# A change to a kernel

A Trainium2 kernel in Tile for eight cores. Each change is traced through the code before it is run; then its result is given, and at the end why.

## The inputs

From the reference program:

~~~python
D_MODEL = 1024
BATCH = 1
SEQ = 512
DEPTH = 1
DA_HEADS = 8
DA_HEAD_DIM = 64
DA_V_DIM = 2 * DA_HEAD_DIM
DA_QK = DA_HEADS * 2 * DA_HEAD_DIM
DA_WIDTH = DA_HEADS * DA_V_DIM
DN_HEADS = 8
DN_KEY_DIM = 128
DN_VAL_DIM = 128
DN_QK = DN_HEADS * DN_KEY_DIM
DN_WIDTH = DN_HEADS * DN_VAL_DIM
DN_CONV = 4
DN_CHUNK = 64
MEM_LEN = 256
CA_HEADS = 4
CA_HEAD_DIM = 256
CA_WIDTH = CA_HEADS * CA_HEAD_DIM
N_BRANCH = 3
BRANCH_WIDTH = 1024
D_FF = 4 * D_MODEL
REL_BUCKETS = 32
REL_MAX_EXACT = 16
REL_MAX_DIST = 128
Q_BLOCK = 128
EPS = 1e-6
IN_SPLITS = (DA_QK, DA_QK, DA_WIDTH,
             DN_QK, DN_QK, DN_WIDTH, DN_WIDTH,
             DN_HEADS, DN_HEADS,
             CA_WIDTH,
             N_BRANCH * D_MODEL)
IN_WIDTH = sum(IN_SPLITS)
SPLIT_IDX = tuple(int(i) for i in np.cumsum(IN_SPLITS)[:-1])
kernel_name = "hybrid_diffattn_gdn_memxattn_gated_merge"
_drawn_inputs = setup_float32
def setup_float32(seed: int = 0) -> dict:
    key = jax.random.key(0)
    ks = jax.random.split(key, 24)
    nrm = jax.random.normal
    f32 = jnp.float32
    return {
        "x": nrm(ks[0], (BATCH, SEQ, D_MODEL), f32),
        "mem": nrm(ks[1], (BATCH, MEM_LEN, D_MODEL), f32),
        "rel_bias": 0.5 * nrm(ks[2], (REL_BUCKETS, DA_HEADS), f32),
        "w_in": nrm(ks[3], (DEPTH, D_MODEL, IN_WIDTH), f32) * D_MODEL ** -0.5,
        "conv_w": nrm(ks[4], (DEPTH, DN_CONV, 2 * DN_QK + DN_WIDTH), f32) * DN_CONV ** -0.5,
        "dn_a_log": jnp.log(jax.random.uniform(ks[5], (DEPTH, DN_HEADS), f32, 1.0, 16.0)),
        "dn_dt_bias": 0.1 * nrm(ks[6], (DEPTH, DN_HEADS), f32),
        "dn_norm_g": 1.0 + 0.1 * nrm(ks[7], (DEPTH, DN_VAL_DIM), f32),
        "da_lambda": 0.1 * nrm(ks[8], (DEPTH, 4, DA_HEAD_DIM), f32),
        "da_subln_g": 1.0 + 0.1 * nrm(ks[9], (DEPTH, DA_V_DIM), f32),
        "mem_norm_g": 1.0 + 0.1 * nrm(ks[10], (DEPTH, D_MODEL), f32),
        "w_mem_kv": nrm(ks[11], (DEPTH, D_MODEL, 2 * CA_WIDTH), f32) * D_MODEL ** -0.5,
        "w_branch": nrm(ks[12], (DEPTH, N_BRANCH, BRANCH_WIDTH, D_MODEL), f32) * BRANCH_WIDTH ** -0.5,
        "w_out": nrm(ks[13], (DEPTH, D_MODEL, D_MODEL), f32) * D_MODEL ** -0.5,
        "ln_mix_pre": 1.0 + 0.1 * nrm(ks[14], (DEPTH, D_MODEL), f32),
        "ln_mix_post": 1.0 + 0.1 * nrm(ks[15], (DEPTH, D_MODEL), f32),
        "ln_ff_pre": 1.0 + 0.1 * nrm(ks[16], (DEPTH, D_MODEL), f32),
        "ln_ff_post": 1.0 + 0.1 * nrm(ks[17], (DEPTH, D_MODEL), f32),
        "w_ff1": nrm(ks[18], (DEPTH, D_MODEL, D_FF), f32) * D_MODEL ** -0.5,
        "w_ff2": nrm(ks[19], (DEPTH, D_FF, D_MODEL), f32) * D_FF ** -0.5,
    }
def setup_float32(seed=0):
    import zlib
    import numpy as np
    out = dict(_drawn_inputs(seed))
    spreads = {}
    factors = {'dn_dt_bias': 36.675,
     'mem_norm_g': 4.746,
     'dn_a_log': 3.177,
     'dn_norm_g': 4.55,
     'da_subln_g': 2.768}
    for name, (base, spread) in spreads.items():
        noise = np.random.default_rng([zlib.crc32(name.encode()), seed]).standard_normal(out[name].shape)
        drawn = base * np.exp(spread * noise) if base else spread * noise
        out[name] = __import__('jax').numpy.asarray(drawn.astype(out[name].dtype))
    for name, factor in factors.items():
        out[name] = (out[name] * factor).astype(out[name].dtype)
    return out
def setup_inputs():
    return {k: jnp.asarray(v).astype(jnp.bfloat16) for k, v in setup_float32(0).items()}
~~~

## The kernel

This version passes the check below. Parts that the changes do not touch are left out, as marked.

~~~python
import math
from contextlib import ExitStack
import numpy as np
import ml_dtypes
import concourse.bass as bass
from concourse import mybir
F32 = mybir.dt.float32
BF = mybir.dt.bfloat16
AF = mybir.ActivationFunctionType
OP = mybir.AluOpType
AX = mybir.AxisListType
ALL8 = ("core_a", "core_b", "hbm")
GROUP = [list(range(8))]
EPS = 1e-6
START_WARM = 40
WARM = 52
NEG = -1e30
SYNC = mybir.DependencyInfo(mybir.DependencyClass.Sync, mybir.DependencyReason.DATA)
LEVELS = (1, 2, 4, 8, 16, 32, 64)
def input_shard_spec():
    return {
        "rel_bias": (None, ALL8),
        "dn_a_log": (None, ALL8),
        "dn_dt_bias": (None, ALL8),
        "w_ff1": (None, None, ALL8),
    }
def _bucket_of(dist):
    d = np.maximum(dist, 1).astype(np.float32)
    large = 16 + (np.log(d / np.float32(16)) / np.float32(np.log(8.0)) * np.float32(16)).astype(np.int32)
    large = np.minimum(large, 31)
    return np.where(dist < 16, dist, large)
def _consts():
    bf = ml_dtypes.bfloat16
    ident = np.eye(128, dtype=np.float32)
# ... lines 35 to 55 left out
def kernel(tc, ins, outs):
    nc = tc.nc
    V, S, G, PE, SP = nc.vector, nc.scalar, nc.gpsimd, nc.tensor, nc.sync
# ... lines 59 to 65 left out
    with ExitStack() as ctx:
        wp = ctx.enter_context(tc.tile_pool(name="wp", bufs=1))
        tp = ctx.enter_context(tc.tile_pool(name="tp", bufs=2))
        PSUM = bass.MemoryType.PSUM
        ps = ctx.enter_context(tc.tile_pool(name="ps", bufs=1, space=PSUM))
        p1 = ExitStack()
        sb = p1.enter_context(tc.tile_pool(name="sb", bufs=1))
        def W(shape, name, dt=BF, tag=None):
            return wp.tile(shape, dt, name=name, tag=tag or name)
        def B(shape, name, dt=BF):
            return sb.tile(shape, dt, name=name, tag=name)
        cnt = [0]
        def T(shape, name, dt=F32, bufs=2):
            cnt[0] += 1
            return tp.tile(shape, dt, name=f"{name}_{cnt[0]}", tag=name, bufs=bufs)
        NB = {"pd": 3, "pa": 2, "pw": 1, "pc": 1, "pg": 1}
        def P(shape, dt=F32, tag="pd"):
            cnt[0] += 1
            return ps.tile(shape, dt, name=f"{tag}_{cnt[0]}", tag=tag, bufs=NB[tag])
        ident = W([128, 128], "ident")
        S.dma_start(out=ident[:], in_=ident_d[:, :])
        rows_a = W([8, 128], "rows_a")
        S.dma_start(out=rows_a[:, :], in_=ins["ln_mix_pre"][0].rearrange("(k p) -> k p", p=128))
# ... lines 89 to 92 left out
        w_in = ins["w_in"][0].rearrange("(k p) n -> p k n", p=128)
        def load_cols(name, off, tag, n=128, mult=128):
            t = W([128, 8, n], name, tag=tag)
            SP.dma_start(out=t[:], in_=w_in[:, :, bass.ds(pid * mult + off, n)])
            return t
# ... lines 98 to 108 left out
        G.dma_start(out=oh[:], in_=oh_d[:, :])
        rel33 = W([33, 1], "rel33")
        V.memset(rel33[32:33, :], 1.0)
        G.dma_start(out=rel33[0:32, :], in_=ins["rel_bias"][:, :])
        G.dma_start(out=rows[0:8, :], in_=ins["mem_norm_g"][0].rearrange("(k p) -> k p", p=128))
        G.dma_start(out=rows[8:16, :], in_=ins["ln_ff_pre"][0].rearrange("(k p) -> k p", p=128))
        G.dma_start(out=rows[16:17, :], in_=ins["da_subln_g"][:, :])
        G.dma_start(out=rows[17:18, :], in_=ins["dn_norm_g"][:, :])
        G.dma_start(out=rows[30:38, :], in_=ins["ln_mix_post"][0].rearrange("(k p) -> k p", p=128))
        G.dma_start(out=rows[38:46, :], in_=ins["ln_ff_post"][0].rearrange("(k p) -> k p", p=128))
        alog = B([128, 1], "alog")
        G.dma_start(out=alog[:], in_=ins["dn_a_log"][0].partition_broadcast(128))
        dtb = B([128, 1], "dtb")
        G.dma_start(out=dtb[:], in_=ins["dn_dt_bias"][0].partition_broadcast(128))
        upper = B([128, 128], "upper", F32)
        G.dma_start(out=upper[:], in_=upper_d[:, :])
        pack = W([128, 10 * 128], "pack")
        G.dma_start(out=pack[:], in_=pack_d[:, :])
        lamv = W([128, 256], "lamv")
        G.dma_start(out=lamv[:], in_=ins["da_lambda"][0].flatten().partition_broadcast(128))
# ... lines 129 to 144 left out
        wbr = ins["w_branch"][0].rearrange("i (k p) n -> i p k n", p=128)
        w_br = [None, None, None]
        ts = [W([128, 2, 1024], f"w_bra{k}", tag=f"b{k}") for k in range(4)]
        for k in range(4):
# ... lines 149 to 155 left out
        for k in range(8):
            t = W([128, 1024], f"w_brb{k}", tag=f"s{4 + k}")
            SP.dma_start(out=t[:], in_=wbr[1, :, k, :])
            w_br[1].append(t[:])
        w_out = W([128, 8, 1024], "w_out")
        w_ov = ins["w_out"][0].rearrange("(k p) n -> p k n", p=128)
# ... lines 162 to 167 left out
        S.preload_act_table_set("natural_log_exp_and_others")
        def warm(after, n):
            with tc.issue_after(after.ins):
                for _ in range(n):
                    PE.matmul(warm_ps[0][:, 0:128], lhsT=onesb[:], rhs=onesb[:], start=True, stop=True)
        mhalf = W([128, 8], "mhalf", F32)
        V.memset(mhalf[:], -0.5)
        epsb = W([128, 3], "epsb", F32)
        V.memset(epsb[:, 2:3], math.log(EPS))
        V.memset(epsb[:, 0:1], EPS)
        V.memset(epsb[:, 1:2], 4 * EPS)
        ones32 = B([128, 128], "ones32", F32)
        V.memset(ones32[:], 1.0)
        onesb = W([128, 128], "onesb")
        V.memset(onesb[:], 1.0)
        warm_ps = [P([128, 512], tag="pc")]
        for _ in range(START_WARM):
            PE.matmul(warm_ps[0][:, 0:128], lhsT=onesb[:], rhs=onesb[:], start=True, stop=True)
        def rsqrt(out, in_, scale, eps, n, tag="rsq_d"):
            t = T([128, 8], tag)
            V.tensor_scalar(out=t[:, 0:n], in0=in_, scalar1=float(scale), scalar2=float(eps), op0=OP.mult, op1=OP.add)
            return G.tensor_tensor(out=out, in0=t[:, 0:n], in1=mhalf[:, 0:n], op=OP.pow)
        def rsqrt_act(out, in_, scale, bias):
            S.activation(out=out, in_=in_, func=AF.Ln, scale=float(scale), bias=bias)
            return S.activation(out=out, in_=out, func=AF.Exp, scale=-0.5)
        pca_ps = P([128, 8], BF, tag="pa")
        PE.transpose(pca_ps[:, :], rows_a[:, :], ident[0:8, 0:8])
        pca = W([128, 8], "pca", F32)
        V.tensor_copy(out=pca[:], in_=pca_ps[:, :])
        ssx = W([128, 4], "ssx", F32)
        rx = W([128, 4], "rx", F32)
        xn = x_sb
        xT = [W([128, 512], f"xT{k}") for k in range(8)]
        trs = [P([128, 2, 512], BF, tag="pd" if k < 3 else "pg") for k in range(4)]
        for t in range(4):
            junk = T([128, 1024], "junk", BF)
            if t % 2 == 0:
                S.activation(out=junk[:], in_=x_sb[t][:], func=AF.Square, accum_out=ssx[:, t:t + 1])
            else:
                V.scalar_tensor_tensor(out=junk[:], in0=x_sb[t][:], scalar=1.0, in1=x_sb[t][:], op0=OP.mult,
                                       op1=OP.mult, accum_out=ssx[:, t:t + 1])
            rsqrt_act(rx[:, t:t + 1], ssx[:, t:t + 1], 1.0 / 1024, epsb[:, 0:1])
            V.tensor_scalar(out=xn[t][:], in0=x_sb[t][:], scalar1=rx[:, t:t + 1], scalar2=None, op0=OP.mult)
            for k in range(8):
                PE.transpose(trs[k // 2][:, k % 2, t * 128:(t + 1) * 128], xn[t][:, k * 128:(k + 1) * 128], ident[:])
        urow = W([1, 640], "urow")
        pr = P([128, 512], tag="pw")
        PE.matmul(pr[0:1, :], lhsT=rel33[:], rhs=oh[:, 0:512], start=True, stop=True)
        S.activation(out=urow[:, 0:512], in_=pr[0:1, :], func=AF.Copy)
        pr = P([128, 128], tag="pa")
        PE.matmul(pr[0:1, :], lhsT=rel33[:], rhs=oh[:, 512:640], start=True, stop=True)
        S.activation(out=urow[:, 512:640], in_=pr[0:1, :], func=AF.Copy)
        R = W([128, 512], "R")
        ua = urow[:]
        toep = bass.AP(tensor=ua.tensor, offset=ua.offset, ap=[[ua.ap[0][0], 1], [1, 128], [1, 512]])
        G.dma_start(out=R[:], in_=toep)
        for k in range(8):
            if k % 2 == 0:
                vx = V.tensor_scalar(out=xT[k][:], in0=trs[k // 2][:, 0, :], scalar1=pca[:, k:k + 1], scalar2=None,
                                     op0=OP.mult)
            else:
                sx = S.activation(out=xT[k][:], in_=trs[k // 2][:, 1, :], func=AF.Copy, scale=pca[:, k:k + 1])
        def proj(w, lo=0, tag="pg", inst=False):
            p = P([128, 512], tag=tag)
            for k in range(8):
                i = PE.matmul(p[:], lhsT=w[:, k, lo:lo + 128], rhs=xT[k][:], start=k == 0, stop=k == 7)
            return (p, i) if inst else p
        late_start = ExitStack()
        late_start.enter_context(tc.issue_after(vx.ins))
        late_start.enter_context(tc.issue_after(sx.ins))
        pcb_ps = P([128, 64], BF, tag="pa")
        PE.transpose(pcb_ps[:, 0:46], rows[:, :], ident[0:46, 0:46])
        pcb = W([128, 46], "pcb", F32)
        V.tensor_copy(out=pcb[:], in_=pcb_ps[:, 0:46])
        V.tensor_copy(out=wtm[:, :, 256:257], in_=wba[:, :, bass.ds(pidv, 1)])
        V.tensor_copy(out=wtm[:, :, 257:258], in_=wba[:, :, bass.ds(pidv + 8, 1)])
# ... lines 244 to 254 left out
        S.activation(out=xc[0][:, 3:515], in_=p[:], func=AF.Copy)
# ... lines 256 to 265 left out
        V.tensor_scalar(out=ba[:, 1, :], in0=ba[:, 1, :], scalar1=dtb[:, 0:1], scalar2=None, op0=OP.add)
        absba = B([128, 8], "absba", F32)
        baf = ba[:].rearrange("p a b -> p (a b)")
        V.scalar_tensor_tensor(out=absba[:], in0=baf, scalar=-1.0, in1=baf, op0=OP.mult, op1=OP.max)
        ealog = B([128, 1], "ealog", F32)
        S.activation(out=ealog[:], in_=alog[:], func=AF.Exp)
        eba = B([128, 8], "eba", F32)
        S.activation(out=eba[:], in_=absba[:], func=AF.Exp, scale=-1.0)
        lnba = B([128, 8], "lnba", F32)
        lni = S.activation(out=lnba[:], in_=eba[:], func=AF.Ln, bias=1.0)
        with tc.issue_after(lni.ins):
            S.preload_act_table_set("exp_and_others")
        lnb = B([128, 4], "lnb", F32)
        V.scalar_tensor_tensor(out=lnb[:], in0=ba[:, 0, :], scalar=0.0, in1=lnba[:, 0:4], op0=OP.min, op1=OP.subtract)
        g = B([128, 4], "g", F32)
        V.scalar_tensor_tensor(out=g[:], in0=ba[:, 1, :], scalar=0.0, in1=lnba[:, 4:8], op0=OP.max, op1=OP.add)
        V.tensor_scalar(out=g[:], in0=g[:], scalar1=ealog[:, 0:1], scalar2=-1.0, op0=OP.mult, op1=OP.mult)
        late_start.close()
        p, pqi = proj(w_q, tag="pd", inst=True)
        vz = S.activation(out=xc[1][:, 3:515], in_=p[:], func=AF.Copy)
        gp = P([128, 16])
        PE.matmul(gp[:, 0:4], lhsT=upper[:], rhs=g[:], start=True, stop=True)
        PE.matmul(gp[:, 4:8], lhsT=ones32[:], rhs=g[:], start=True, stop=True)
        gcl = B([128, 8], "gcl", F32)
        V.tensor_copy(out=gcl[:], in_=gp[:, 0:8])
        gcol, glast = gcl[:, 0:4], gcl[:, 4:8]
        sc_in = B([128, 16], "sc_in", F32)
        V.tensor_copy(out=sc_in[:, 0:8], in_=gcl[:])
        V.tensor_tensor(out=sc_in[:, 8:12], in0=glast, in1=gcol, op=OP.subtract)
        V.tensor_tensor(out=sc_in[:, 12:16], in0=gcol, in1=lnb[:], op=OP.add)
        sce = B([128, 20], "sce", F32)
        S.activation(out=sce[:, 0:16], in_=sc_in[:], func=AF.Exp)
        S.activation(out=sce[:, 16:20], in_=lnb[:], func=AF.Exp)
        e_g, e_last, e_tail, e_bg, beta = (sce[:, 4 * i:4 * i + 4] for i in range(5))
        ngcol = B([128, 4], "ngcol", F32)
        V.tensor_scalar(out=ngcol[:], in0=gcol, scalar1=-1.0, scalar2=None, op0=OP.mult)
        gbc = B([128, 4, 128], "gbc", F32)
        G.tensor_copy(out=gbc[:], in_=g[:].unsqueeze(2).to_broadcast([128, 4, 128]))
# ... lines 304 to 307 left out
        gl = B([128, 4, 128], "gl", F32)
        V.tensor_tensor(out=gl[:], in0=gr[:], in1=mask_l.unsqueeze(1).to_broadcast([128, 4, 128]), op=OP.add)
        V.tensor_tensor(out=ga[:], in0=gr[:], in1=mask_a.unsqueeze(1).to_broadcast([128, 4, 128]), op=OP.add)
        e1, e3 = ga, gl
        def bc(a):
            return a.unsqueeze(2).to_broadcast([128, 4, 128])
        hi = []
        def conv(s):
            p = P([128, 4, 128])
            for t in range(4):
                for j in range(4):
                    PE.matmul(p[:, t, :], lhsT=xc[s][:, t * 128 + j:t * 128 + j + 128], rhs=dg[s][:, j, :],
                              start=j == 0, stop=j == 3)
            th = T([128, 4, 128], "th")
            S.activation(out=th[:], in_=p[:], func=AF.Tanh, scale=0.5)
            h = B([128, 4, 128], f"h{s}")
            hi.append(V.scalar_tensor_tensor(out=h[:], in0=th[:], scalar=1.0, in1=p[:], op0=OP.add, op1=OP.mult))
            return h
        rqk = B([128, 2, 4], "rqk", F32)
        ssqk = B([128, 2, 4], "ssqk", F32)
        def l2hat(h, i):
            sqt = T([128, 4, 128], "sqt", bufs=1)
            if i == 0:
                V.tensor_tensor(out=sqt[:], in0=h[:], in1=h[:], op=OP.mult)
                V.tensor_reduce(out=ssqk[:, i, :], in_=sqt[:], axis=AX.X, op=OP.add)
            else:
                for c in range(4):
                    S.activation(out=sqt[:, c, :], in_=h[:, c, :], func=AF.Square, accum_out=ssqk[:, i, c:c + 1])
            pw = rsqrt(rqk[:, i, :], ssqk[:, i, :], 1.0 if i == 0 else 128.0, 4 * EPS if i == 0 else 512 * EPS, 4)
            return pw
        def hat(h, i):
            ht = B([128, 4, 128], f"hat{i}")
            V.tensor_tensor(out=ht[:], in0=h[:], in1=bc(rqk[:, i, :]), op=OP.mult)
            return ht
        def tr4(src, name, eng):
            p = P([128, 4, 128], BF)
            for c in range(4):
                PE.transpose(p[:, c, :], src[:, c, :], ident[:])
            o = B([128, 4, 128], name)
            if eng == 0:
                V.tensor_copy(out=o[:], in_=p[:])
            else:
                S.activation(out=o[:], in_=p[:], func=AF.Copy)
            return o
        hk = conv(0)
        for c in range(4):
            S.activation(out=e3[:, c, :], in_=gl[:, c, :], func=AF.Exp, scale=-1.0, bias=sc_in[:, 12 + c:13 + c])
        l2hat(hk, 0)
        khat = hat(hk, 0)
        p = proj(w_v, tag="pg")
        S.activation(out=xc[2][:, 3:515], in_=p[:], func=AF.Copy)
        hq = conv(1)
        pw = l2hat(hq, 1)
        ssm = W([128, 2], "ssm", F32)
        rm = W([128, 2], "rm", F32)
        mn = mem_sb
        for t in range(2):
            junk = T([128, 1024], "junk", BF)
            S.activation(out=junk[:], in_=mem_sb[t][:], func=AF.Square, accum_out=ssm[:, t:t + 1])
        rsqrt(rm[:], ssm[:], 1.0 / 1024, EPS, 2, "rsq_m")
        kT = tr4(khat, "kT", 0)
        p = P([128, 4, 128])
# ... lines 370 to 372 left out
        V.scalar_tensor_tensor(out=negL[:], in0=p[:], scalar=-1.0, in1=e3[:], op0=OP.mult, op1=OP.mult)
        xi = []
        XX = [B([128, 2, 2, 128], f"XX{h}") for h in range(2)]
        def x_init():
            idb = ident[:].unsqueeze(1).to_broadcast([128, 2, 128])
            for hh in range(2):
                p = P([128, 2, 128])
                for c in range(2):
                    PE.matmul(p[:, c, :], lhsT=nls[0][:, hh * 2 + c, :], rhs=ident[:], start=True, stop=True)
                V.tensor_tensor(out=XX[hh][:, 0], in0=p[:], in1=idb, op=OP.add)
                xi.append(V.tensor_tensor(out=XX[hh][:, 1], in0=nls[0][:, hh * 2:hh * 2 + 2, :], in1=idb, op=OP.add))
        nls = []
        for li in range(len(LEVELS)):
            t = B([128, 4, 128], f"nl{li}")
            with tc.issue_after(pw.ins):
                nli = (V if li < 3 else G).tensor_tensor(out=t[:], in0=negL[:],
                                                         in1=lvm[li].unsqueeze(1).to_broadcast([128, 4, 128]), op=OP.mult)
            if li == 1:
                x_init()
            nls.append(t)
        def part(ap, s, odd):
            return ap.rearrange("p c (b two s) -> p (c b) two s", two=2, s=s)[:, :, odd, :]
        def level(li):
            s = LEVELS[li]
            nb = 64 // s
# ... lines 398 to 422 left out
        V.tensor_scalar(out=nbg[:], in0=e_bg, scalar1=-1.0, scalar2=None, op0=OP.mult)
        hb = B([128, 4], "hb", F32)
        V.tensor_scalar(out=hb[:], in0=beta, scalar1=0.5, scalar2=None, op0=OP.mult)
# ... lines 426 to 431 left out
        G.tensor_tensor(out=qd[:], in0=qhat[:], in1=bc(e_g), op=OP.mult)
        vk = B([128, 4, 256], "vk")
        with tc.issue_after(nli.ins):
            G.tensor_tensor(out=vk[:, :, 128:256], in0=khat[:], in1=bc(nbg[:]), op=OP.mult)
            G.tensor_tensor(out=vk[:, :, 0:128], in0=hv[:], in1=bc(hb[:]), op=OP.mult)
        kt = B([128, 4, 128], "kt")
        with tc.issue_after(nli.ins):
            G.tensor_tensor(out=kt[:], in0=khat[:], in1=bc(e_tail), op=OP.mult)
        qT = tr4(qhat, "qT", 1)
# ... lines 441 to 444 left out
        V.tensor_tensor(out=aT[:], in0=p[:], in1=e1[:], op=OP.mult)
# ... lines 446 to 448 left out
        thz = T([128, 4, 128], "th")
        S.activation(out=thz[:], in_=zf[:], func=AF.Tanh, scale=0.5)
        sz = B([128, 4, 128], "sz", F32)
        G.tensor_tensor(out=thz[:], in0=thz[:], in1=zf[:], op=OP.mult)
        G.tensor_tensor(out=sz[:], in0=thz[:], in1=zf[:], op=OP.add)
        level(6)
        last_act = []
        gth = [W([128, 512], f"gth{i}") for i in range(3)]
        def gate(i, tag):
            p = proj(w_g[i], tag=tag)
            last_act.append(S.activation(out=gth[i][:], in_=p[:], func=AF.Tanh, scale=0.5))
        uw = B([128, 4, 256], "uw")
        for hh in range(2):
# ... lines 462 to 464 left out
            if hh == 0:
                V.tensor_copy(out=uw[:, 0:2, :], in_=p[:])
            else:
                S.activation(out=uw[:, 2:4, :], in_=p[:], func=AF.Copy)
        sbf = [B([128, 128], f"sbf{c}") for c in range(3)]
        sf = B([128, 128], "sf", F32)
        sp0 = P([128, 128])
        PE.matmul(sp0[:], lhsT=kt[:, 0, :], rhs=uw[:, 0, 0:128], start=True, stop=True)
        V.tensor_copy(out=sbf[0][:], in_=sp0[:])
        V.tensor_copy(out=sf[:], in_=sp0[:])
# ... lines 475 to 477 left out
        amT = B([128, 2, 128], "amT")
        S.activation(out=amT[:], in_=am[:], func=AF.Copy)
        for c in (1, 2):
            p = P([128, 128])
            PE.matmul(p[:], lhsT=kt[:, c, :], rhs=uw[:, c, 0:128], start=True, stop=False)
            PE.matmul(p[:], lhsT=amT[:, c - 1, :], rhs=sbf[c - 1][:], start=False, stop=True)
            V.scalar_tensor_tensor(out=sbf[c][:], in0=sf[:], scalar=e_last[:, c:c + 1], in1=p[:], op0=OP.mult, op1=OP.add)
            if c < 2:
                V.scalar_tensor_tensor(out=sf[:], in0=sf[:], scalar=e_last[:, c:c + 1], in1=p[:], op0=OP.mult, op1=OP.add)
        gate(0, "pg")
        qe = P([128, 3, 128])
        for c in (1, 2, 3):
            PE.matmul(qe[:, c - 1, :], lhsT=uw[:, c, 128:256], rhs=aT[:, c, :], start=True, stop=True)
        qeT = B([128, 3, 128], "qeT")
        V.tensor_tensor(out=qeT[:], in0=qe[:], in1=qdT[:, 1:4, :], op=OP.add)
        ybT = W([128, 512], "ybT")
        sso = W([128, 4], "sso", F32)
        ro = B([128, 4], "ro", F32)
        gdn = B([128, 1], "gdn", F32)
        V.tensor_scalar(out=gdn[:], in0=pcb[:, 17:18], scalar1=0.5, scalar2=None, op0=OP.mult)
        po = P([128, 4, 128])
        for c in range(4):
            PE.matmul(po[:, c, :], lhsT=aT[:, c, :], rhs=uw[:, c, 0:128], start=True, stop=c == 0)
            if c > 0:
                PE.matmul(po[:, c, :], lhsT=qeT[:, c - 1, :], rhs=sbf[c - 1][:], start=False, stop=True)
        for c in range(4):
            jk = T([128, 128], "jk", BF)
            S.activation(out=jk[:], in_=po[:, c, :], func=AF.Square, accum_out=sso[:, c:c + 1])
        oz32 = T([128, 4, 128], "sqt", bufs=1)
        V.tensor_tensor(out=oz32[:], in0=po[:], in1=sz[:], op=OP.mult)
        rsqrt(ro[:], sso[:], 1.0 / 128, EPS, 4)
        oz = sb.tile([128, 4, 128], BF, name="oz", tag="hat1")
        V.tensor_tensor(out=oz[:], in0=oz32[:], in1=bc(ro[:]), op=OP.mult)
        gate(1, "pd")
        pt = P([128, 4, 128], BF)
        for c in range(4):
            PE.transpose(pt[:, c, :], oz[:, c, :], ident[:])
        S.activation(out=ybT[:], in_=pt[:].rearrange("p a b -> p (a b)"), func=AF.Copy, scale=gdn[:, 0:1])
        p1.close()
        late = ctx.enter_context(tc.tile_pool(name="late", bufs=1, reuse_waits="tile"))
        late_tiles = [late.tile([128, 2, 1024], BF, name=f"w2e{i}", tag=f"w2e{i}") for i in range(8)]
        ordered = tc.issue_after(hi[1].ins)
        ordered.__enter__()
        lam_t = T([128, 128], "lam_t", bufs=1)
        lam_s = W([128, 2], "lam_s", F32)
        V.tensor_tensor(out=lam_t[:].rearrange("p (a b) -> p a b", a=2),
                        in0=lamv[:].rearrange("p (a c b) -> p a c b", a=2, c=2)[:, :, 0, :],
                        in1=lamv[:].rearrange("p (a c b) -> p a c b", a=2, c=2)[:, :, 1, :], op=OP.mult)
        V.tensor_reduce(out=lam_s[:], in_=lam_t[:].rearrange("p (a b) -> p a b", a=2), axis=AX.X, op=OP.add)
        lam_e = W([128, 2], "lam_e", F32)
        S.activation(out=lam_e[:], in_=lam_s[:], func=AF.Exp)
        lam_neg = W([128, 1], "lam_neg", F32)
        V.scalar_tensor_tensor(out=lam_neg[:], in0=lam_e[:, 1:2], scalar=-0.2, in1=lam_e[:, 0:1], op0=OP.add,
                               op1=OP.subtract)
        ordered.__exit__(None, None, None)
        qz = W([128, 2, 512], "qz")
        V.memset(qz[:], 0.0)
        p = proj(w_daq, tag="pa")
        S.activation(out=qz[0:64, 0, :], in_=p[0:64, :], func=AF.Copy)
        S.activation(out=qz[64:128, 1, :], in_=p[64:128, :], func=AF.Copy)
        kda = W([128, 512], "kda")
        p = proj(w_dak, tag="pa")
        S.activation(out=kda[:], in_=p[:], func=AF.Copy)
        yaT = W([128, 512], "yaT")
        gsub = W([128, 1], "gsub", F32)
        V.tensor_scalar(out=gsub[:], in0=pcb[:, 16:17], scalar1=0.8, scalar2=None, op0=OP.mult)
        ssa = W([128, 4], "ssa", F32)
        ra = W([128, 4], "ra", F32)
        for qb in (3, 2, 1, 0):
            kc = (qb + 1) * 128
            pps, sms = [], []
            for m in range(2):
                sp_ = P([128, 512], tag="pa")
                PE.matmul(sp_[:, 0:kc], lhsT=qz[:, m, qb * 128:(qb + 1) * 128], rhs=kda[:, 0:kc], start=True, stop=False)
                lo = max(kc - 256, 0)
                PE.matmul(sp_[:, lo:kc], lhsT=anti, rhs=R[:, 512 - kc + lo:512], start=False, stop=True)
                mx = T([128, 1], f"mx{m}")
                V.tensor_reduce(out=mx[:], in_=sp_[:, 0:kc], axis=AX.X, op=OP.max)
                V.tensor_scalar(out=mx[:], in0=mx[:], scalar1=-0.125, scalar2=None, op0=OP.mult)
                pp = T([128, 512], f"pp{m}", BF)
                sm = T([128, 1], f"sm{m}")
                last_act.append(S.activation(out=pp[:, 0:kc], in_=sp_[:, 0:kc], func=AF.Exp, scale=0.125, bias=mx[:],
                                             accum_out=sm[:]))
                pps.append(pp)
                sms.append(sm)
            c1 = T([128, 1], "c1")
            V.reciprocal(out=c1[:], in_=sms[1][:])
            V.scalar_tensor_tensor(out=c1[:], in0=c1[:], scalar=lam_neg[:, 0:1], in1=sms[0][:], op0=OP.mult, op1=OP.mult)
            z2 = T([128, 1], "z2")
            V.scalar_tensor_tensor(out=z2[:], in0=sms[0][:], scalar=EPS, in1=sms[0][:], op0=OP.mult, op1=OP.mult)
            ww = T([128, 512], "ww", BF)
            V.scalar_tensor_tensor(out=ww[:, 0:kc], in0=pps[1][:, 0:kc], scalar=c1[:], in1=pps[0][:, 0:kc], op0=OP.mult,
                                   op1=OP.add)
            work = P([128, 512], tag="pw")
            pt = work[:, 0:256].bitcast(BF)
            for kb in range(qb + 1):
                PE.transpose(pt[:, kb * 128:(kb + 1) * 128], ww[:, kb * 128:(kb + 1) * 128], ident[:])
            wTd = T([128, 512], "wTd", BF)
            V.tensor_copy(out=wTd[:, 0:kc], in_=pt[:, 0:kc])
            po = work[:, 256:384]
            for kb in range(qb + 1):
                PE.matmul(po, lhsT=wTd[:, kb * 128:(kb + 1) * 128], rhs=vda[:, kb, :], start=kb == 0, stop=kb == qb)
            jk = T([128, 128], "jka", BF)
            S.activation(out=jk[:], in_=po, func=AF.Square, accum_out=ssa[:, qb:qb + 1])
            V.scalar_tensor_tensor(out=z2[:], in0=ssa[:, qb:qb + 1], scalar=1.0 / 128, in1=z2[:], op0=OP.mult, op1=OP.add)
            G.tensor_tensor(out=ra[:, qb:qb + 1], in0=z2[:], in1=mhalf[:, 0:1], op=OP.pow)
            on = T([128, 128], "on", BF)
            V.tensor_scalar(out=on[:], in0=po, scalar1=ra[:, qb:qb + 1], scalar2=None, op0=OP.mult)
            pt = work[:, 384:448].bitcast(BF)
            PE.transpose(pt, on[:], ident[:])
            yai = S.activation(out=yaT[:, qb * 128:(qb + 1) * 128], in_=pt, func=AF.Copy, scale=gsub[:, 0:1])
        for t in range(2):
            V.tensor_scalar(out=mn[t][:], in0=mem_sb[t][:], scalar1=rm[:, t:t + 1], scalar2=None, op0=OP.mult)
        mT = W([128, 8, 256], "mT", tag="q3")
        for kk in range(2):
            tr = P([128, 4, 256], BF, tag="pc")
            for j in range(4):
                for t in range(2):
                    k = kk * 4 + j
                    PE.transpose(tr[:, j, t * 128:(t + 1) * 128], mn[t][:, k * 128:(k + 1) * 128], ident[:])
            for j in range(4):
                k = kk * 4 + j
                S.activation(out=mT[:, k, :], in_=tr[:, j, :], func=AF.Copy, scale=pcb[:, k:k + 1])
        mkT = W([128, 2, 256], "mkT")
        p = P([128, 2, 256], tag="pc")
        for j in range(2):
            for k in range(8):
                PE.matmul(p[:, j, :], lhsT=w_mk[:, k, j * 128:(j + 1) * 128], rhs=mT[:, k, :], start=k == 0, stop=k == 7)
        S.activation(out=mkT[:], in_=p[:], func=AF.Copy)
        mv = W([128, 2, 128], "mv")
        p = P([128, 2, 128], tag="pc")
        for j in range(2):
            for k in range(8):
                PE.matmul(p[:, j, :], lhsT=mT[:, k, j * 128:(j + 1) * 128], rhs=w_mv[:, k, :], start=k == 0, stop=k == 7)
        S.activation(out=mv[:], in_=p[:], func=AF.Copy)
        cqT = [W([128, 512], f"cqT{j}") for j in range(2)]
        for j in range(2):
            p = proj(w_cq, j * 128)
            S.activation(out=cqT[j][:], in_=p[:], func=AF.Copy)
        pn = W([128, 4, 256], "pn")
        for tt in range(2):
            p = P([128, 2, 256], tag="pc" if tt == 0 else "pd")
            for j in range(2):
                t = tt * 2 + j
                for kd in range(2):
                    PE.matmul(p[:, j, :], lhsT=cqT[kd][:, t * 128:(t + 1) * 128], rhs=mkT[:, kd, :], start=kd == 0,
                              stop=kd == 1)
            mx = T([128, 2], "mxc")
            V.tensor_reduce(out=mx[:], in_=p[:], axis=AX.X, op=OP.max)
            V.tensor_scalar(out=mx[:], in0=mx[:], scalar1=-0.0625, scalar2=None, op0=OP.mult)
            sm = T([128, 2], "smc")
            pc = T([128, 2, 256], "pc", BF, bufs=1)
            for j in range(2):
                last_act.append(S.activation(out=pc[:, j, :], in_=p[:, j, :], func=AF.Exp, scale=0.0625,
                                             bias=mx[:, j:j + 1], accum_out=sm[:, j:j + 1]))
            V.reciprocal(out=sm[:], in_=sm[:])
            for j in range(2):
                V.tensor_scalar(out=pn[:, tt * 2 + j, :], in0=pc[:, j, :], scalar1=sm[:, j:j + 1], scalar2=None, op0=OP.mult)
        gate(2, "pg")
        pt = P([128, 2, 512], BF, tag="pc")
        for mb in range(2):
            for t in range(4):
                PE.transpose(pt[:, mb, t * 128:(t + 1) * 128], pn[:, t, mb * 128:(mb + 1) * 128], ident[:])
        pcT = W([128, 2, 512], "pcT")
        V.tensor_copy(out=pcT[:, 0], in_=pt[:, 0])
        S.activation(out=pcT[:, 1], in_=pt[:, 1], func=AF.Copy)
        p = P([128, 512], tag="pc")
        for mb in range(2):
            PE.matmul(p[:], lhsT=mv[:, mb, :], rhs=pcT[:, mb, :], start=mb == 0, stop=mb == 1)
        ycT = W([128, 512], "ycT")
        yci = S.activation(out=ycT[:], in_=p[:], func=AF.Copy)
        w1 = [W([128, 512], f"w1_{k}", tag=f"xT{k}") for k in range(8)]
        w2 = [late_tiles[0:4], late_tiles[4:8], [W([128, 2, 1024], f"w2b{k}", tag=f"b{k}") for k in range(4)],
              [W([128, 2, 1024], f"w2q{k}", tag=f"q{k}") for k in range(4)]]
        w2v = ins["w_ff2"][0].rearrange("(r m p) n -> m p r n", p=128, m=4)
        w1v = ins["w_ff1"][0].rearrange("(k p) n -> k p n", p=128)
        paced = []
        def load_w2(i, after=None, js=range(4)):
            for j in js:
                d = SP.dma_start(out=w2[i][j][:], in_=w2v[i, :, 2 * j:2 * j + 2, :])
                first = paced[-2] if len(paced) > 1 else None
                for one in (first, after):
                    if one is not None:
                        tc.add_manual_dep(d.ins, one.ins.name, SYNC, reason="pace of the weight loads")
                paced.append(d)
        load_w2(0)
        load_w2(1, js=(0,))
        grv = [W([128, 8, 64], f"grv{i}") for i in range(3)]
        yrv = [W([128, 8, 64], f"yrv{i}") for i in range(3)]
        mix = W([128, 8, 64], "mix", tag="gth0")
        def exchange(pairs, stream=None):
            with tc.collective(replica_groups=GROUP, shared_outs=[dst[:] for _, dst in pairs], sems=len(pairs),
                               stream=stream) as cc:
                for i, (src, dst) in enumerate(pairs):
                    cc.remote_dma_broadcast_einops(dst[:], src[:].rearrange("p (s f) -> p s f", s=8),
                                                   remote_sem=cc.sems[i], rearrange="R p S f -> S p R f")
                for i, (src, dst) in enumerate(pairs):
                    cc.wait_inc(cc.sems[i], 16, acquire=[dst[:]])
        acc = [None]
        def branch(i):
            p = P([128, 8, 64], tag="pd")
            for oc in range(8):
                for k in range(8):
                    mi = PE.matmul(p[:, oc, :], lhsT=w_br[i][k][:, oc * 128:(oc + 1) * 128], rhs=yrv[i][:, k, :],
                                   start=k == 0, stop=k == 7)
                    if i == 2 and oc == 0 and k == 0:
                        load_w2(1, mi, (1, 2, 3))
                        for kk in range(8):
                            d = SP.dma_start(out=w1[kk][:], in_=w1v[kk])
                            tc.add_manual_dep(d.ins, mi.ins.name, SYNC, reason="weights after the exchange")
            t = W([128, 8, 64], f"mixt{i}", F32, tag=("pn", "xr", "pcT")[i])
            mxi = V.scalar_tensor_tensor(out=t[:], in0=grv[i][:], scalar=1.0, in1=p[:], op0=OP.add, op1=OP.mult)
            if acc[0] is None:
                acc[0] = t
            elif i == 2:
                V.tensor_tensor(out=acc[0][:], in0=acc[0][:], in1=t[:], op=OP.add)
            else:
                V.tensor_tensor(out=mix[:], in0=acc[0][:], in1=t[:], op=OP.add)
            return mxi
        exchange([(gth[0], grv[0]), (ybT, yrv[1]), (gth[1], grv[1]), (gth[2], grv[2])])
        branch(1)
        exchange([(yaT, yrv[0]), (ycT, yrv[2])], "y")
        branch(2)
        mxi = branch(0)
        with ExitStack() as after:
            for one in last_act + [yci, yai]:
                after.enter_context(tc.issue_after(one.ins))
            S.preload_act_table_set("natural_log_exp_and_others")
            xresT = W([128, 8, 64], "xresT")
            xg2 = W([128, 8, 64], "xg2", F32, tag="pack")
            g12 = W([128, 8], "g12", F32)
            G.tensor_tensor(out=g12[:], in0=pcb[:, 30:38], in1=pcb[:, 8:16], op=OP.mult)
            pt = P([128, 8, 64], BF, tag="pg")
            for k in range(8):
                PE.transpose(pt[:, k, :], xr[:, k * 128:(k + 1) * 128], ident[0:64, 0:64])
            S.activation(out=xresT[:], in_=pt[:], func=AF.Copy)
            G.tensor_tensor(out=xg2[:], in0=xresT[:], in1=pcb[:, 8:16].unsqueeze(2).to_broadcast([128, 8, 64]), op=OP.mult)
        load_w2(3, mxi, (0, 1))
        def bk(a):
            return a.unsqueeze(1).to_broadcast([128, 8, 64])
        def gk(lo):
            return pcb[:, lo:lo + 8].unsqueeze(2).to_broadcast([128, 8, 64])
        def tok_ssq(src):
            sq = T([128, 8, 64], "sq", BF)
            pp_ = P([128, 64], tag="pw")
            for h in range(2):
                S.activation(out=sq[:, 4 * h:4 * h + 4], in_=src[:, 4 * h:4 * h + 4], func=AF.Square)
                for k in range(4 * h, 4 * h + 4):
                    i = PE.matmul(pp_[:], lhsT=onesb[:], rhs=sq[:, k, :], start=k == 0, stop=k == 7)
            return pp_, i
        po = P([128, 8, 64], tag="pc")
        for oc in range(8):
# ... lines 730 to 735 left out
        V.tensor_tensor(out=og[:], in0=po[:], in1=g12[:].unsqueeze(2).to_broadcast([128, 8, 64]), op=OP.mult)
        n2 = [W([128, 4, 64], f"n2_{h}") for h in range(2)]
        for h in range(2):
            sl = slice(4 * h, 4 * h + 4)
            V.tensor_tensor(out=og[:, sl], in0=og[:, sl], in1=r1[:].unsqueeze(1).to_broadcast([128, 4, 64]), op=OP.mult)
            n2i = V.tensor_tensor(out=n2[h][:], in0=og[:, sl], in1=xg2[:, sl], op=OP.add)
        n2r = [W([128, 8, 256], f"n2r{h}", tag=f"c{h}") for h in range(2)]
        hid = [W([128, 512], f"hid{m}", tag=("kda", "mkT", "R", "vda")[m]) for m in range(4)]
        hidr = [W([128, 8, 64], f"hidr{m}", tag=("cqT0", "cqT1", "hr2", "hr3")[m]) for m in range(4)]
        with tc.collective(replica_groups=GROUP, shared_outs=[t[:] for t in n2r], sems=2) as cc:
            for h in range(2):
                cc.remote_dma_broadcast_einops(n2r[h][:], n2[h][:].rearrange("p k t -> p (k t)"), remote_sem=cc.sems[h],
# ... lines 748 to 751 left out
        warm(si, WARM)
        pm = [P([128, 512], tag="pd" if m < 3 else "pg") for m in range(4)]
        for h in range(2):
            for m in range(4):
# ... lines 756 to 769 left out
        V.tensor_tensor(out=hg[:], in0=hg[:], in1=bk(r1[:]), op=OP.mult)
        V.tensor_tensor(out=hres[:], in0=hg[:], in1=xresT[:], op=OP.add)
        pp_, _ = tok_ssq(hres)
        e2 = W([128, 64], "e2", F32)
        S.activation(out=e2[:], in_=pp_[:], func=AF.Ln, scale=1.0 / 1024, bias=epsb[:, 0:1])
        S.activation(out=e2[:], in_=e2[:], func=AF.Exp, scale=2.0, bias=epsb[:, 2:3])
# ... lines 776 to 789 left out
        V.scalar_tensor_tensor(out=r3[:], in0=pp_[:], scalar=1.0 / 1024, in1=e2[:], op0=OP.mult, op1=OP.add)
        S.activation(out=r3[:], in_=r3[:], func=AF.Ln)
        S.activation(out=r3[:], in_=r3[:], func=AF.Exp, scale=-0.5)
        fg = T([128, 8, 64], "th")
        V.tensor_tensor(out=fg[:], in0=pf[:], in1=gk(38), op=OP.mult)
# ... lines 795 to 815 left out
        S.dma_start(out=ov[1], in_=finr[1][:])
~~~

## The check

Each version is built for the chip and then run in the instruction-level simulator with its race detector on. The run must end, and the outputs must be finite and agree with the reference within bounds. A version can fail by a data race, a semaphore race, a deadlock, NaN or inf, wrong values, a read of memory that it has not written, or a refusal by the build. The simulator fills memory that was never written with NaN and refuses most reads of bytes that still belong to an earlier tile. Tile gives a tile its slot at its first write; tiles of one tag take their slots in the order in which the code first writes them, while other ready work may be reordered; a deadlock over slots is found when the kernel is built. The race detector takes semaphore waits and drains, with what follows from them, as order. Queue order serves between TensorE's matmuls and transposes, except in the row-tile case below; on another engine it does not order a compute instruction's write after an earlier compute instruction's read, whatever the distance. It also counts as data races, when nothing orders them, two engines on one PSUM bank and 32-partition quadrant, reads included; two matmuls from different row tiles of one tiling mode into one bank and quadrant; and two Pool instructions in which different Q7 cores both read or both write the same 16 partitions, the cores being counted from each operand's start partition. A wait on an engine's compute instruction covers its earlier compute instructions. Most reads of SBUF or PSUM bytes last written under another tensor's name are refused, padding included.

## Change 1, to the kernel above

~~~diff
--- before.py
+++ after.py
@@ -187,6 +187,11 @@
             t = T([128, 8], tag)
             V.tensor_scalar(out=t[:, 0:n], in0=in_, scalar1=float(scale), scalar2=float(eps), op0=OP.mult, op1=OP.add)
             return G.tensor_tensor(out=out, in0=t[:, 0:n], in1=mhalf[:, 0:n], op=OP.pow)
+        def rsqrt_sum(out, in_, eps):
+            n = in_.shape[-1]
+            t = T([128, 8], "rsq_s")
+            V.tensor_scalar(out=t[:, 0:n], in0=in_, scalar1=eps, scalar2=None, op0=OP.add)
+            return G.tensor_tensor(out=out, in0=t[:, 0:n], in1=mhalf[:, 0:n], op=OP.pow)
         def rsqrt_act(out, in_, scale, bias):
             S.activation(out=out, in_=in_, func=AF.Ln, scale=float(scale), bias=bias)
             return S.activation(out=out, in_=out, func=AF.Exp, scale=-0.5)
@@ -333,7 +338,10 @@
             else:
                 for c in range(4):
                     S.activation(out=sqt[:, c, :], in_=h[:, c, :], func=AF.Square, accum_out=ssqk[:, i, c:c + 1])
-            pw = rsqrt(rqk[:, i, :], ssqk[:, i, :], 1.0 if i == 0 else 128.0, 4 * EPS if i == 0 else 512 * EPS, 4)
+            if i == 0:
+                pw = rsqrt_sum(rqk[:, i, :], ssqk[:, i, :], 4 * EPS)
+            else:
+                pw = rsqrt(rqk[:, i, :], ssqk[:, i, :], 128.0, 512 * EPS, 4)
             return pw
         def hat(h, i):
             ht = B([128, 4, 128], f"hat{i}")
@@ -484,7 +492,6 @@
             V.scalar_tensor_tensor(out=sbf[c][:], in0=sf[:], scalar=e_last[:, c:c + 1], in1=p[:], op0=OP.mult, op1=OP.add)
             if c < 2:
                 V.scalar_tensor_tensor(out=sf[:], in0=sf[:], scalar=e_last[:, c:c + 1], in1=p[:], op0=OP.mult, op1=OP.add)
-        gate(0, "pg")
         qe = P([128, 3, 128])
         for c in (1, 2, 3):
             PE.matmul(qe[:, c - 1, :], lhsT=uw[:, c, 128:256], rhs=aT[:, c, :], start=True, stop=True)
@@ -494,7 +501,7 @@
         sso = W([128, 4], "sso", F32)
         ro = B([128, 4], "ro", F32)
         gdn = B([128, 1], "gdn", F32)
-        V.tensor_scalar(out=gdn[:], in0=pcb[:, 17:18], scalar1=0.5, scalar2=None, op0=OP.mult)
+        V.tensor_scalar(out=gdn[:], in0=pcb[:, 17:18], scalar1=0.5 * math.sqrt(128), scalar2=None, op0=OP.mult)
         po = P([128, 4, 128])
         for c in range(4):
             PE.matmul(po[:, c, :], lhsT=aT[:, c, :], rhs=uw[:, c, 0:128], start=True, stop=c == 0)
@@ -505,10 +512,10 @@
             S.activation(out=jk[:], in_=po[:, c, :], func=AF.Square, accum_out=sso[:, c:c + 1])
         oz32 = T([128, 4, 128], "sqt", bufs=1)
         V.tensor_tensor(out=oz32[:], in0=po[:], in1=sz[:], op=OP.mult)
-        rsqrt(ro[:], sso[:], 1.0 / 128, EPS, 4)
+        rsqrt_sum(ro[:], sso[:], 128 * EPS)
         oz = sb.tile([128, 4, 128], BF, name="oz", tag="hat1")
         V.tensor_tensor(out=oz[:], in0=oz32[:], in1=bc(ro[:]), op=OP.mult)
-        gate(1, "pd")
+        gate(0, "pd")
         pt = P([128, 4, 128], BF)
         for c in range(4):
             PE.transpose(pt[:, c, :], oz[:, c, :], ident[:])
@@ -540,10 +547,11 @@
         S.activation(out=kda[:], in_=p[:], func=AF.Copy)
         yaT = W([128, 512], "yaT")
         gsub = W([128, 1], "gsub", F32)
-        V.tensor_scalar(out=gsub[:], in0=pcb[:, 16:17], scalar1=0.8, scalar2=None, op0=OP.mult)
+        V.tensor_scalar(out=gsub[:], in0=pcb[:, 16:17], scalar1=0.8 * math.sqrt(128), scalar2=None, op0=OP.mult)
         ssa = W([128, 4], "ssa", F32)
         ra = W([128, 4], "ra", F32)
-        for qb in (3, 2, 1, 0):
+        yai = []
+        def da_block(qb):
             kc = (qb + 1) * 128
             pps, sms = [], []
             for m in range(2):
@@ -564,7 +572,7 @@
             V.reciprocal(out=c1[:], in_=sms[1][:])
             V.scalar_tensor_tensor(out=c1[:], in0=c1[:], scalar=lam_neg[:, 0:1], in1=sms[0][:], op0=OP.mult, op1=OP.mult)
             z2 = T([128, 1], "z2")
-            V.scalar_tensor_tensor(out=z2[:], in0=sms[0][:], scalar=EPS, in1=sms[0][:], op0=OP.mult, op1=OP.mult)
+            V.scalar_tensor_tensor(out=z2[:], in0=sms[0][:], scalar=128 * EPS, in1=sms[0][:], op0=OP.mult, op1=OP.mult)
             ww = T([128, 512], "ww", BF)
             V.scalar_tensor_tensor(out=ww[:, 0:kc], in0=pps[1][:, 0:kc], scalar=c1[:], in1=pps[0][:, 0:kc], op0=OP.mult,
                                    op1=OP.add)
@@ -579,13 +587,12 @@
                 PE.matmul(po, lhsT=wTd[:, kb * 128:(kb + 1) * 128], rhs=vda[:, kb, :], start=kb == 0, stop=kb == qb)
             jk = T([128, 128], "jka", BF)
             S.activation(out=jk[:], in_=po, func=AF.Square, accum_out=ssa[:, qb:qb + 1])
-            V.scalar_tensor_tensor(out=z2[:], in0=ssa[:, qb:qb + 1], scalar=1.0 / 128, in1=z2[:], op0=OP.mult, op1=OP.add)
-            G.tensor_tensor(out=ra[:, qb:qb + 1], in0=z2[:], in1=mhalf[:, 0:1], op=OP.pow)
+            rsqrt_sum(ra[:, qb:qb + 1], ssa[:, qb:qb + 1], z2[:, 0:1])
             on = T([128, 128], "on", BF)
             V.tensor_scalar(out=on[:], in0=po, scalar1=ra[:, qb:qb + 1], scalar2=None, op0=OP.mult)
             pt = work[:, 384:448].bitcast(BF)
             PE.transpose(pt, on[:], ident[:])
-            yai = S.activation(out=yaT[:, qb * 128:(qb + 1) * 128], in_=pt, func=AF.Copy, scale=gsub[:, 0:1])
+            yai.append(S.activation(out=yaT[:, qb * 128:(qb + 1) * 128], in_=pt, func=AF.Copy, scale=gsub[:, 0:1]))
         for t in range(2):
             V.tensor_scalar(out=mn[t][:], in0=mem_sb[t][:], scalar1=rm[:, t:t + 1], scalar2=None, op0=OP.mult)
         mT = W([128, 8, 256], "mT", tag="q3")
@@ -598,6 +605,7 @@
             for j in range(4):
                 k = kk * 4 + j
                 S.activation(out=mT[:, k, :], in_=tr[:, j, :], func=AF.Copy, scale=pcb[:, k:k + 1])
+        da_block(3)
         mkT = W([128, 2, 256], "mkT")
         p = P([128, 2, 256], tag="pc")
         for j in range(2):
@@ -610,12 +618,13 @@
             for k in range(8):
                 PE.matmul(p[:, j, :], lhsT=mT[:, k, j * 128:(j + 1) * 128], rhs=w_mv[:, k, :], start=k == 0, stop=k == 7)
         S.activation(out=mv[:], in_=p[:], func=AF.Copy)
+        da_block(2)
         cqT = [W([128, 512], f"cqT{j}") for j in range(2)]
         for j in range(2):
             p = proj(w_cq, j * 128)
             S.activation(out=cqT[j][:], in_=p[:], func=AF.Copy)
         pn = W([128, 4, 256], "pn")
-        for tt in range(2):
+        def ca_scores(tt):
             p = P([128, 2, 256], tag="pc" if tt == 0 else "pd")
             for j in range(2):
                 t = tt * 2 + j
@@ -633,7 +642,10 @@
             V.reciprocal(out=sm[:], in_=sm[:])
             for j in range(2):
                 V.tensor_scalar(out=pn[:, tt * 2 + j, :], in0=pc[:, j, :], scalar1=sm[:, j:j + 1], scalar2=None, op0=OP.mult)
-        gate(2, "pg")
+        ca_scores(0)
+        da_block(1)
+        ca_scores(1)
+        da_block(0)
         pt = P([128, 2, 512], BF, tag="pc")
         for mb in range(2):
             for t in range(4):
@@ -646,6 +658,7 @@
             PE.matmul(p[:], lhsT=mv[:, mb, :], rhs=pcT[:, mb, :], start=mb == 0, stop=mb == 1)
         ycT = W([128, 512], "ycT")
         yci = S.activation(out=ycT[:], in_=p[:], func=AF.Copy)
+        gate(1, "pg")
         w1 = [W([128, 512], f"w1_{k}", tag=f"xT{k}") for k in range(8)]
         w2 = [late_tiles[0:4], late_tiles[4:8], [W([128, 2, 1024], f"w2b{k}", tag=f"b{k}") for k in range(4)],
               [W([128, 2, 1024], f"w2q{k}", tag=f"q{k}") for k in range(4)]]
@@ -694,13 +707,15 @@
             else:
                 V.tensor_tensor(out=mix[:], in0=acc[0][:], in1=t[:], op=OP.add)
             return mxi
-        exchange([(gth[0], grv[0]), (ybT, yrv[1]), (gth[1], grv[1]), (gth[2], grv[2])])
-        branch(1)
-        exchange([(yaT, yrv[0]), (ycT, yrv[2])], "y")
+        exchange([(ybT, yrv[1]), (gth[0], grv[0])])
+        with tc.issue_after(yai[-1].ins):
+            branch(1)
+        gate(2, "pg")
+        exchange([(gth[1], grv[1]), (yaT, yrv[0]), (ycT, yrv[2]), (gth[2], grv[2])], "y")
         branch(2)
         mxi = branch(0)
         with ExitStack() as after:
-            for one in last_act + [yci, yai]:
+            for one in last_act + [yci] + yai:
                 after.enter_context(tc.issue_after(one.ins))
             S.preload_act_table_set("natural_log_exp_and_others")
             xresT = W([128, 8, 64], "xresT")
~~~

### Trace

1. The hunks in order.
- `rsqrt_sum` is new: a [128, 8] F32 temporary under tag "rsq_s", one V add, one G pow with `mhalf`.
- `l2hat` uses it for i == 0.
- `gate(0, "pg")` before `qe` goes.
- `gdn` gains a factor sqrt(128).
- `ro` comes from `rsqrt_sum(ro[:], sso[:], 128 * EPS)`, and `gate(1, "pd")` becomes `gate(0, "pd")`.
- `gsub` gains sqrt(128), the qb loop becomes `da_block`, and `yai` becomes a list.
- `z2` uses 128 * EPS, and `ra` comes from `rsqrt_sum` with `z2[:, 0:1]` as scalar.
- `da_block(3)`, `(2)`, `(1)`, `(0)` are interleaved with the memory branch; the tt loop becomes `ca_scores`; `gate(2, "pg")` moves away.
- `gate(1, "pg")` follows `yci`.
- The exchanges are regrouped, `branch(1)` sits under `issue_after`, and `gate(2, "pg")` follows it.
- The `after` list takes `+ yai`.

2. Is `rsqrt_sum` legal and sized right? `ssqk[:, 0, :]` gives n = 4, `sso[:]` gives 4, `ssa[:, qb:qb+1]` gives 1; all fit in 8 columns. `scalar1` is a Python float twice and a [128, 1] F32 SBUF pointer once, which the Trainium skill's Vector engine page allows as a per-partition scalar. Inputs are SBUF tiles, so G's pow touches no PSUM. `t` is written in columns 0:n and read in the same columns. Two slots of 32 bytes a partition are added.

3. Do the values hold? For i == 0 the old scale was 1.0 and eps 4 * EPS, which is unchanged. For `ro`: (s + 128 EPS)^-0.5 equals (s/128 + EPS)^-0.5 / sqrt(128); `gdn`, which scales `ybT`, carries 0.5 * sqrt(128), so the product is the old one. For `ra`: the argument is ssa + 128 EPS s0^2, again 128 times the old one, and `gsub` carries sqrt(128). The bf16 tiles `oz` and `on` shrink by 11.3 with the same relative precision. The algebra closes.

4. `z2` was updated in place before; now it is only read, by V, as pointer scalar of the add. Its writer is V's `scalar_tensor_tensor` of the same block, under the same name. Tile tracks the read-after-write. Closed.

5. Could moving `da_block` starve PSUM slots? The block uses "pa" (2 slots) and "pw" (1). Between the blocks the memory branch uses "pc", "pg" and, for tt = 1, "pd". Block 3: two `sp_` tiles in "pa", each last read by its Exp; `work` in "pw", last read by `yai`'s Copy. Block 2 then reuses them. No tile of tags "pa" or "pw" from outside the block is written between block 3 and block 0: `proj(w_daq, tag="pa")` and `proj(w_dak, tag="pa")` stand before, and `tok_ssq` after. The "pc" sequence is tr, tr, mkT, mv, scores(0), pt, p, as before. The "pg" sequence is cq0, cq1, gate(1), gate(2), then the `xr` transposes. Each has its reader written before the next writer. No cycle of slots appears.

6. Does `da_block` read data ready before it? `qz`, `kda`, `R`, `vda`, `lam_neg`, `gsub`, `mhalf` are all written earlier in the text than the first call. `ca_scores(1)` reads `cqT` and `mkT`, written before `ca_scores(0)`. `pn` is filled for tt = 0 and 1 before the transposes. The SBUF tag "pc" with bufs=1 serves scores(0), then scores(1), after the two normalising reads. Closed.

7. Do the late gates still find their inputs? `gate(2, "pg")` reads `xT` and `w_g[2]`. The `xT` slots are retaken by `w1` only in `branch(2)`, at `SP.dma_start(out=w1[kk][:], ...)`, which is written after gate(2). The slots b and q are retaken at later loads; `load_w2(0)` and `load_w2(1, js=(0,))` write `late_tiles` only. The tags of `w_g` are in left-out lines. Each of gth[0], gth[1], gth[2] is written by one gate call. gth[0] stands in the first exchange, after gate(0); gth[1] and gth[2] in the second, after gate(1) and gate(2). `mix` under tag "gth0" is first written in `branch(0)`, after the exchange that reads gth[0]. Closed on the sending side.

8. On the receiving side, is each `grv` filled before its branch reads it? The new first exchange is `exchange([(ybT, yrv[1]), (gth[0], grv[0])])`. Its `shared_outs` are yrv[1] and grv[0], with waits `cc.wait_inc(cc.sems[i], 16, acquire=[dst[:]])` on those two only. Next `branch(1)` runs with i = 1. First matmul oc = 0, k = 0 reads `yrv[1][:, 0, :]`; the last, oc = 7, k = 7, reads `yrv[1][:, 7, :]`. Both are delivered.
Then comes `V.scalar_tensor_tensor(out=t[:], in0=grv[i][:], scalar=1.0, in1=p[:], ...)` with i = 1, so it reads `grv[1]`.

9. Who wrote `grv[1]` by then? `grv` is `[W([128, 8, 64], f"grv{i}") for i in range(3)]`, each with its own tag and no memset. The only writer is an exchange pair with `grv[1]` as destination, and that pair, `(gth[1], grv[1])`, is now in the second exchange, written after `branch(1)`. Formerly all three gates went in the one exchange ahead of `branch(1)`.
Could Tile move the read behind the delivery? Dependencies follow the order of the text: the read comes first, so the later remote write is a write after a read, and must stay behind it. The read therefore precedes the first write of this tile on every schedule.

10. Does the `issue_after(yai[-1].ins)` around `branch(1)` rescue it? It ties only instructions on the engine of `yai[-1]`, ScalarE; `branch(1)` traces PE and V work. It would not order a remote write in any case, since that write is traced later. The suspicion is confirmed: 64 × 8 bf16 elements a partition are read with no writer under that name.

11. The remaining places. `branch(2)` reads grv[2] and yrv[2], `branch(0)` reads grv[0] and yrv[0]; all arrive in one of the two exchanges before them. `last_act` holds all three gates when the `after` block is entered, and `+ yai` adds four Copies on the same engine. Neither adds a fault.

12. Forecast. The arithmetic rescaling and the interleaving hold. The certain fault is `branch(1)` reading `grv[1]` before any exchange fills it: gate 0 was sent early where gate 1 is needed. It is met as a read of a tile never written, whose memory is NaN in the simulator. A build that stops at a tile without a slot, or NaN seen downstream, are weaker alternatives for the same line.

Verdict before the run: it reads memory that it has not written, or goes out of bounds (chance of passing: 3 in 100).

### Result

The version read memory that it had not written, or went out of bounds.

~~~text
concourse.bass_interp.WorkerFailure: Worker process crashed during simulation: 1 (exit code 1), 2 (exit code 1), 3 (exit code 1), 4 (exit code 1), 5 (exit code 1), 6 (exit code 1), 7 (exit code 1), 8 (exit code 1)
Worker 1 raised RuntimeError: Attempt to read data for sbuf tensor grv1_1273 (id: 269) accessed memory that's uninitialized
(The other workers' errors are in this exception's `raised`, and on stderr.)
~~~

## Trying a fix

Steps 8 and 9 found this fault: `grv1_1273` in the message is `grv[1]`, which `branch(1)` reads as `grv[i][:]` before its delivery. The pair must join the first exchange; `gate(1, "pg")` already stands before it, so no gate or early send need move.

~~~diff
--- before.py
+++ after.py
@@ -708,9 +708,9 @@
                 V.tensor_tensor(out=mix[:], in0=acc[0][:], in1=t[:], op=OP.add)
             return mxi
-        exchange([(ybT, yrv[1]), (gth[0], grv[0])])
+        exchange([(ybT, yrv[1]), (gth[0], grv[0]), (gth[1], grv[1])])
         with tc.issue_after(yai[-1].ins):
             branch(1)
         gate(2, "pg")
-        exchange([(gth[1], grv[1]), (yaT, yrv[0]), (ycT, yrv[2]), (gth[2], grv[2])], "y")
+        exchange([(yaT, yrv[0]), (ycT, yrv[2]), (gth[2], grv[2])], "y")
         branch(2)
         mxi = branch(0)
~~~

`branch(1)` now reads `grv[1]` after a wait that acquires it, and each of the six destinations is still delivered once. The semaphores become three and three instead of two and four, six in all as before. No tile, tag or slot order changes. The remaining risk is a race or wrong value after `branch(1)`, where the failing run never arrived; the rescaling and the later reads were traced sound, so passing is likely. Chance of passing: 88 in 100.

The patched version passed the check.

The run confirms that `branch(1)` finds `grv[1]` delivered and that the rest of change 1 passes with it; the patched version was not run on a chip. The patch cures the fault. It gives up sending `gth[1]` with the exchange "y"; gate 0 stays early. Another place to mend is the merge of `branch(1)`, which could be written after the exchange "y" instead.

## Why change 1 failed

The deciding rule is a settled fact of the tools: `cc.wait_inc`, as called here, executes nothing by itself, and this core's later accesses of the `acquire=` buffers wait for the count. A read written ahead of it does not wait for that count.

In the kernel before the change the same read was safe, because `(gth[1], grv[1])` stood in the one exchange before `branch(1)`.

A chip would be harmed too (not run): the read precedes the delivery in the code, so branch 1 would be gated with whatever bytes lay there.

The trace in hindsight. The forecast was right. Steps 8 and 9 decided it, and step 10 rightly denied `issue_after` any rescue. Step 7 does not name `mT = W([128, 8, 256], "mT", tag="q3")`, which is the first to take slot q3, in the memory branch, before gate(1) and gate(2) are written. The patched version keeps that order and passes, so no fault came of it. Step 6 counted `vda` among the tiles written earlier, and its writer is in left-out lines; step 7 left the tags of `w_g` open for the same reason. The pass of the patched version, which keeps the late gates, the rescaled norms and the interleaved `da_block` calls, settles those doubts along with the slot order of step 5.

To carry over. When a change regroups the pairs of a collective into earlier and later exchanges, list for each consumer every received buffer it reads, elementwise operands included, and check that the pair delivering each one is written before that read.
